# A change to a kernel

A Trainium2 kernel in raw Bass. Each change is traced through the code before it is run; then its result is given, and at the end why.

## The inputs

From the reference program:

~~~python
D_MODEL = 1024
BATCH = 1
SEQ = 256
DEPTH = 2
GRID_W = 64
CTX_LEN = 256
N_MIXERS = 4
DIFF_MIXER = 0
NA_MIXER = 1
GQA_MIXER = 2
CONV_MIXER = 3
HEAD_DIM = 64
ATTN_SCALE = HEAD_DIM ** -0.5
DIFF_HEADS = D_MODEL // (2 * HEAD_DIM)
NA_HEADS = D_MODEL // HEAD_DIM
NA_WR = 8
NA_WC = 16
NA_QC = 16
NA_KC = NA_QC + NA_WC
GQA_Q_HEADS = D_MODEL // HEAD_DIM
GQA_KV_HEADS = 4
GQA_GROUP = GQA_Q_HEADS // GQA_KV_HEADS
ROPE_THETA = 10000.0
Q_BLOCK = 128
CONV_WIDTH = 3
N_EXPERTS = 16
N_GROUPS = 4
GROUP_SIZE = N_EXPERTS // N_GROUPS
GROUP_SCORE_TOPK = 2
TOPK_GROUPS = 1
TOP_K = 2
EXPERT_FF = 512
NORM_EPS = 1e-6
NEG_INF = -1e30
kernel_name = 'hybrid_interleaved_diffusion_trunk_shared_router_moe'
_drawn_inputs = setup_inputs
def setup_inputs(seed: int = 0) -> dict:
    key = jax.random.key(seed)
    keys = iter(jax.random.split(key, 64))
    def nrm(shape, scale):
        return jax.random.normal(next(keys), shape, jnp.float32) * scale
    def gain(shape):
        return 1.0 + nrm(shape, 0.02)
    n_a, n_b, n_c, n_d = (len(range(m, DEPTH, N_MIXERS)) for m in range(N_MIXERS))
    d = D_MODEL
    fan = d ** -0.5
    return {
        'x': nrm((BATCH, SEQ, d), 1.0),
        'c': nrm((BATCH, d), 1.0),
        'ctx': nrm((BATCH, CTX_LEN, d), 1.0),
        'c_ctx': nrm((d,), 1.0),
        'ada_w': nrm((DEPTH, d, 6 * d), 0.5 * fan),
        'ada_b': nrm((DEPTH, 6 * d), 0.02),
        'norm1_g': gain((DEPTH, d)),
        'norm2_g': gain((DEPTH, d)),
        'final_norm_g': gain((d,)),
        'diff_w_qkv': nrm((n_a, d, 3 * d), fan),
        'diff_w_o': nrm((n_a, d, d), fan),
        'diff_lambda_q1': nrm((n_a, HEAD_DIM), 0.1),
        'diff_lambda_k1': nrm((n_a, HEAD_DIM), 0.1),
        'diff_lambda_q2': nrm((n_a, HEAD_DIM), 0.1),
        'diff_lambda_k2': nrm((n_a, HEAD_DIM), 0.1),
        'diff_subln_g': gain((n_a, 2 * HEAD_DIM)),
        'na_w_qkv': nrm((n_b, d, 3 * d), fan),
        'na_w_o': nrm((n_b, d, d), fan),
        'na_rpb': nrm((n_b, NA_HEADS, 2 * NA_WR - 1, 2 * NA_WC - 1), 0.1),
        'gqa_w_qkv': nrm((n_c, d, (GQA_Q_HEADS + 2 * GQA_KV_HEADS) * HEAD_DIM), fan),
        'gqa_w_o': nrm((n_c, GQA_Q_HEADS * HEAD_DIM, d), fan),
        'gqa_q_norm_g': gain((n_c, HEAD_DIM)),
        'gqa_k_norm_g': gain((n_c, HEAD_DIM)),
        'conv_w_in': nrm((n_d, d, 3 * d), fan),
        'conv_w': nrm((n_d, CONV_WIDTH, d), CONV_WIDTH ** -0.5),
        'conv_w_out': nrm((n_d, d, d), fan),
        'router_w': nrm((d, N_EXPERTS), fan),
        'router_bias': nrm((N_EXPERTS,), 0.01),
        'moe_w_gate': nrm((DEPTH, N_EXPERTS, d, EXPERT_FF), fan),
        'moe_w_up': nrm((DEPTH, N_EXPERTS, d, EXPERT_FF), fan),
        'moe_w_down': nrm((DEPTH, N_EXPERTS, EXPERT_FF, d), EXPERT_FF ** -0.5),
    }
def setup_inputs(seed=0):
    import zlib
    import numpy as np
    out = dict(_drawn_inputs(seed))
    spreads = {}
    factors = {'final_norm_g': 9.164, 'diff_subln_g': 3.757, 'na_rpb': 25.848}
    for name, (base, spread) in spreads.items():
        noise = np.random.default_rng([zlib.crc32(name.encode()), seed]).standard_normal(out[name].shape)
        drawn = base * np.exp(spread * noise) if base else spread * noise
        out[name] = jnp.asarray(drawn.astype(out[name].dtype))
    for name, factor in factors.items():
        out[name] = (out[name] * factor).astype(out[name].dtype)
    return out
~~~

## The kernel

This version passes the check below. Parts that the changes do not touch are left out, as marked.

~~~python
import math
from contextlib import ExitStack
import numpy as np
import concourse.bass as bass
from concourse import mybir
F32 = mybir.dt.float32
F32R = mybir.dt.float32r
I32 = mybir.dt.int32
ALU = mybir.AluOpType
ACT = mybir.ActivationFunctionType
X_AXIS = mybir.AxisListType.X
P = 128
D = 1024
KC = D // P
# ... lines 15 to 17 left out
TILES = (SEQ + CTX) // P
CTX_TILES = CTX // P
GRID_W = 64
# ... lines 21 to 29 left out
LAMBDA_INIT = 0.8 - 0.6 * math.exp(-0.3 * 0)
N_EXP, N_GRP = 16, 4
GRP = N_EXP // N_GRP
FF = 512
STRIP = 512
NEG = 1e30
NO_ROW = 100000
SLOTS = 32
# ... lines 38 to 48 stand in the diff
for _name, _n in CONST_PARTS:
    CONST_AT[_name] = (_at, _at + _n)
    _at += _n
CONST_COLS = _at
VEC_ROWS = {"c_ctx": (0, 8), "c": (8, 16), "norm1": (16, 32), "norm2": (32, 48), "subln": (48, 49)}
N_VEC = 49
def constants():
    t = np.zeros((P, CONST_COLS), np.float32)
    def put(name, a):
        lo, hi = CONST_AT[name]
        t[:, lo:hi] = a
    p = np.arange(P)
    put("ident", np.eye(P))
    mirrored = p // GRID_W * GRID_W + GRID_W - 1 - p % GRID_W
    put("mirror", mirrored[:, None] == p[None, :])
    put("before", p[:, None] < p[None, :])
# ... lines 65 to 70 stand in the diff
    put("dest", p[:, None] + P * np.arange(2 * TILES) + 1)
    tok = np.arange(SEQ)
    inv = (np.float32(ROPE_THETA) ** (-np.arange(HD // 4, dtype=np.float32) / np.float32(HD // 4))).astype(np.float32)
    row, col = (tok // GRID_W).astype(np.float32), (tok % GRID_W).astype(np.float32)
    ang = np.concatenate([row[:, None] * inv, col[:, None] * inv], -1).astype(np.float32)
    put("cos", np.cos(ang).reshape(2, P, 32).transpose(1, 0, 2).reshape(P, 64))
    put("sin", np.sin(ang).reshape(2, P, 32).transpose(1, 0, 2).reshape(P, 64))
    c = mirrored % GRID_W
    c0 = np.clip(c - NA_WC // 2, 0, GRID_W - NA_WC)[:, None]
    keys = np.arange(GRID_W)[None, :]
    valid = (keys >= c0) & (keys < c0 + NA_WC)
    put("valid", valid)
    put("invalid", np.where(valid, 0.0, -NEG))
    return t
def build_trunk(nc, x, c, ctx, c_ctx, ada_w, ada_b, norm1_g, norm2_g, final_norm_g, diff_w_qkv, diff_w_o,
# ... lines 86 to 88 left out
    with ExitStack() as stack:
        def sb(name, shape, dt=F32):
            return stack.enter_context(nc.sbuf_tensor(name, shape, dt))
        def sem(name):
            return stack.enter_context(nc.semaphore(name))
        def over(name, kb, shape, dt=F32):
            with ExitStack() as shared:
                if kb > 0:
                    shared.enter_context(nc.sbuf_tensor(f"below_{name}", [P, kb * 256], F32))
                return shared.enter_context(nc.sbuf_tensor(name, shape, dt))
# ... lines 99 to 114 left out
        moe = over("moe", H_KB, [P, KC * TILES * P])
# ... lines 116 to 119 left out
        sb("arena", [P, 256 * ARENA_KB])
        cst = sb("cst", [P, CONST_COLS])
        resid = sb("resid", [P, TILES, D])
        vec = sb("vec", [P, N_VEC])
        adab = sb("adab", [P, LAYERS * 48])
        cond = sb("cond", [P, KC, 32])
        mod = sb("mod", [P, LAYERS, 48, 2])
        mod_rows = sb("mod_rows", [96, P])
        rw = sb("rw", [P, KC, N_EXP])
        rbias = sb("rbias", [P, N_EXP])
        lam = sb("lam", [P, 8])
        subln = sb("subln", [P, 1])
        stat = sb("stat", [P, 4, 4 * DIFF_HEADS])
        att = sb("att", [P, 4, 8])
# ... lines 134 to 140 stand in the diff
        vec_rows = small_in[:, 0:P]
        adab_rows = small_in[:, P:2 * P]
        lam_in = small_in[:, 2 * P:2 * P + 4 * HD].rearrange("p (a b) -> p a b", b=HD)
        lam_products = small_in[:, 4 * P:4 * P + 2 * HD].rearrange("p (a b) -> p a b", b=HD)
        def tm(l, t):
            if l == 0:
                return tm_all[:, t]
            return tm_ctx[:, t] if t < CTX_TILES else tm_lat[:, t - CTX_TILES]
# ... lines 149 to 157 left out
        def moe_part(at, n):
            return moe[:, at:at + n]
        rt = moe_part(0, 1024).rearrange("p (i w) -> p i w", w=TILES * N_EXP)
        oh_slot = moe_part(1024, 2 * TILES * SLOTS).rearrange("p (q s) -> p q s", s=SLOTS)
        oh_blk = moe_part(1280, 4 * TILES * BLK_COLS).rearrange("p (i q s) -> p i q s", i=2, s=BLK_COLS)
        ones = moe_part(2080, P)
        blk_none = moe_part(1024, DG)
        blk_in = [moe_part(2208 + b * DG, DG) for b in range(2)]
        blk_inT = moe_part(2720, DG).rearrange("p (k s) -> p k s", s=SLOTS)
# ... lines 167 to 172 stand in the diff
        mod_dram = [nc.dram_tensor(f"mod_rows_{l}", [96, P], F32) for l in range(LAYERS)]
        def const(name, n=None):
            lo, hi = CONST_AT[name]
            return cst[:, lo:hi]
        ident = const("ident")
        s_small = sem("vectors_loaded")
        s_late = sem("late_vectors_loaded")
        s_whi, s_wlo = sem("weights_high"), sem("weights_low")
# ... lines 181 to 185 left out
        s_set = sem("fills_done")
# ... lines 187 to 191 left out
        s_v = sem("vector_steps")
# ... lines 193 to 268 left out
        for l in range(LAYERS):
# ... lines 270 to 274 left out
            def add(kind, j, entry, slot):
                index[kind, j] = len(plan_l)
                plan_l.append(entry + (slot,))
            def add_ada(a, slot):
                add("ada", a, (ada_w[a // ADA], a % ADA, s_ada, a + 1), slot)
            def add_qkv(g, slot):
                last = max(n for n, (gg, _) in enumerate(jobs) if gg == g)
                add("qkv", g, (QKV[l][0], g, s_qm[l], last + 1), slot)
            def add_wo(j):
                add("wo", j, (WO[l][0], j, s_wm[l], 2 * len(TILES_OF[l]) - 1 + j), j)
            if l == 0:
                for a, slot in enumerate((KT_STRIP, VAL_STRIP, 2, 1)):
                    add_ada(a, slot)
# ... lines 288 to 294 left out
                for a, slot in enumerate((0, 1, LATE_STRIP, LATE_STRIP + 1)):
                    add_ada(ADA_ATT + a, slot)
# ... lines 297 to 309 left out
        def before_in_slot(l, slot, j):
            return max((i for i in range(j) if strips[l][i][4] == slot), default=None)
        def expert_part(w, which):
            return expert_sets[:, which, w, :].rearrange("p (k n) -> p k n", n=D if w == 2 else STRIP)
        def gate_and_up(which, k, g):
            return expert_sets[:, which, 0:2, k * STRIP + g * FG:k * STRIP + (g + 1) * FG]
        def wait_strip(eng, l, j):
            slot = strips[l][j][4]
            eng.wait_ge(s_ld[slot], 16 * sum(entry[4] == slot for entry in sum(strips[:l], []) + strips[l][:j + 1]))
# ... lines 319 to 325 left out
        def split_weights(eng, l, p, half):
            g = qkv_jobs[l][[pos[0] for pos in qkv_pos[l]].index(p)][0]
            st = at[l]["qkv", g]
            number = HALF_STRIPS * l + 2 * p + half
            high = w_high[(2 * p + half) % 3][:]
            ks = slice(half * KC // 2, (half + 1) * KC // 2)
            if eng is nc.scalar:
                wait_strip(eng, l, st)
                if half == 1 and p > 0:
                    eng.wait_ge(s_half, 6 * l + p)
                elif p > 1:
                    first = [pos[0] for pos in qkv_pos[l]].index(p - 1)
                    eng.wait_ge(s_qm[l], first)
                eng.copy(high, strip(l, st)[:, ks]).then_inc(s_whi, 1)
            else:
                eng.wait_ge(s_whi, number + 1)
                eng.tensor_tensor(w_low[:, strips[l][st][4], ks], strip(l, st)[:, ks], high,
                                  ALU.subtract).then_inc(s_wlo, 1)
        def split_inputs(eng, l, s, half):
            ks, cols = slice(half * KC // 2, (half + 1) * KC // 2), slice(s * CTX, s * CTX + (CTX, SEQ)[s])
            number = sum(HALF_INPUTS[:l]) + 2 * s + half
            if eng is nc.scalar:
                for copied in (s_heA, s_heD):
                    eng.wait_ge(copied[l], s * KC // 2 + (half + 1) * KC // 4)
                eng.copy(x_high[:, ks, cols], hT[:, ks, cols]).then_inc(s_xhi, 1)
            else:
                eng.wait_ge(s_xhi, number + 1)
                eng.tensor_tensor(x_low[:, ks, cols], hT[:, ks, cols], x_high[:, ks, cols],
                                  ALU.subtract).then_inc(s_xlo, 1)
        STREAM_BANKS = [(0, 1, 2, 3), (2, 3, 6, 7)]
        def stream_in(eng, l, s):
            for half in range(2):
                j = 2 * half + (eng is nc.vector)
                eng.wait_ge(s_ht[l][s], j + 1)
                for c in range(2):
# ... lines 361 to 364 left out
                    if eng is nc.scalar:
                        eng.activation(dst, src, ACT.Identity, bias=shift, scale=scale).then_inc(s_heA[l], 1)
                    else:
                        eng.tensor_scalar(dst, src, scale, shift, ALU.mult, ALU.add).then_inc(s_heD[l], 1)
                split_inputs(eng, l, s, half)
# ... lines 370 to 384 left out
        N_QK = [sum(i is not None for i in qk_index[l]) for l in range(LAYERS)]
# ... lines 386 to 395 left out
        block = stack.enter_context(nc.Block())
        @block.sync
        def _(sp):
# ... lines 399 to 407 left out
            def load_strip(l, j):
                src, g, _, _, slot = strips[l][j]
                last = before_in_slot(l, slot, j)
                if last is not None:
                    _, _, used, value, _ = strips[l][last]
                    sp.wait_ge(used, value)
                sp.dma_start(strip(l, j), src.rearrange("(k p) n -> p k n", p=P)[:, :, g * STRIP:(g + 1) * STRIP]) \
                    .then_inc(s_ld[slot], 16)
# ... lines 416 to 421 left out
            for i, v in enumerate((diff_lambda_q1, diff_lambda_k1, diff_lambda_q2, diff_lambda_k2)):
                sp.dma_start(lam_in[:, i, :], v.broadcast_to([P, HD])).then_inc(s_late, 16)
            sp.dma_start(rbias[:], router_bias.partition_broadcast(P)).then_inc(s_late, 16)
            sp.dma_start(rw[:], router_w.rearrange("(k p) e -> p k e", p=P)).then_inc(s_late, 16)
            def load_rows(l, targets):
                for i, piece, s in targets:
                    src = bass.AP(mod_dram[l], (piece * KC * 2 + s) * P, [[0, P], [2 * P, KC], [1, P]])
# ... lines 429 to 436 left out
            sp.wait_ge(s_modD, 16)
            sp.wait_ge(s_qt[0], N_QK[0])
            for i in range(3):
                load_rows(0, [(2 * i + s, 2 + i, s) for s in range(2)])
                load_strip(0, late + 1 + i)
            for j in range(late + 4, len(strips[0])):
                load_strip(0, j)
            def expert_weights(l, w, e, which):
# ... lines 445 to 452 stand in the diff
                    expert_weights(l, w, e, which)
            def load_experts(l):
                for w, used, value in ((0, s_sc, len(units[l])), (1, s_sc, len(units[l])), (2, s_pv, len(units[l]))):
                    sp.wait_ge(used[l], value)
                    expert_weights(l, w, 1, 1)
                for w, used, value in ((0, s_wm, 2 * NT[l] - 1), (1, s_wm, 2 * NT[l])):
                    sp.wait_ge(used[l], value)
                    expert_weights(l, w, 2, 2)
                if l == 0:
                    sp.wait_ge(s_we[0], 2 * NT[0])
                    load_rows(0, [(s, 5, s) for s in range(2)])
                sp.wait_ge(s_hst[l], 16 * NT[l])
                sp.wait_ge(s_h2t[l], 2 * NT[l])
                expert_weights(l, 2, 2, 2)
                sp.wait_ge(s_idx[l], 1)
                with sp.Fori(0, (N_EXP - 4) // 3) as i:
                    for which in range(3):
# ... lines 470 to 476 stand in the diff
                    sp.sem_inc(s_turn_sp, 1)
                for m, t in enumerate(TILES_OF[l]):
                    if m >= 2:
                        sp.wait_ge(s_cb[l], m - 1)
                    for k in range(2):
                        src = y_dram[l][k * TILES * P + m * P:k * TILES * P + (m + 1) * P, :]
                        sp.dma_start(val[:, 2 * (m % 2) + k], src).then_inc(s_yl[l][m % 2], 16)
            for w, used, value in ((0, s_ada, 2 * ADA - 1), (1, s_ada, 2 * ADA), (2, s_adt, 2 * ADA)):
# ... lines 485 to 494 left out
            for par in range(2):
                for h in range(NA_HEADS):
                    src = bass.AP(na_rpb.tensor, h * RPB_H * RPB_W + (NA_WR - 1 - 2 - par) * RPB_W + NA_WC - GRID_W,
# ... lines 498 to 516 left out
        @block.gpsimd
        def _(pool):
# ... lines 519 to 523 left out
                pool.memset(dst, value).then_inc(s_set, 1)
                pool.wait_ge(s_set, fills[0])
            fill(cond[:], 0.0)
            for l in range(LAYERS):
                pool.wait_ge(s_lg[l], NT[l])
                fill(ones, 1.0)
                h_rows = h_dram[l][0:NT[l] * P].rearrange("n (g f) -> (n g) f", g=GROUPS)
                made = y_dram[l].rearrange("n (g f) -> (n g) f", g=GROUPS)
# ... lines 532 to 538 stand in the diff
                                            bass.IndirectOffsetOnAxis(ap=gather_idx[:, b:b + 1], axis=0),
                                            bounds_check=last_row, oob_is_err=False).then_inc(m_ga[l][b], 16)
                def scatter(b, src):
                    pool.indirect_dma_start(made, bass.IndirectOffsetOnAxis(ap=scatter_idx[:, b:b + 1], axis=0), src, None,
                                            bounds_check=last_made, oob_is_err=False).then_inc(m_sc[l][b], 16)
                pool.tensor_copy(gather_idx[:], slot_idx[:, 0:2]).then_inc(m_ix[l], 1)
                pool.wait_ge(m_ix[l], 2)
                pool.wait_ge(s_hst[l], 16 * NT[l])
# ... lines 547 to 550 left out
                pool.tensor_copy(scatter_idx[:, 1:2], slot_idx[:, 2 * BLK_COLS - 1:2 * BLK_COLS]).then_inc(m_ix[l], 1)
                pool.tensor_copy(scatter_idx[:, 0:1], slot_idx[:, 2 * BLK_COLS - 1:2 * BLK_COLS]).then_inc(m_ix[l], 1)
# ... lines 553 to 563 left out
                with pool.Fori(1, pairs) as j:
                    for b in range(2):
                        pool.wait_ge(m_xt[l], 2 * j + b + 1)
                        in_turn()
                        pool.tensor_copy(gather_idx[:, b:b + 1], slot_idx[:, bass.ds(2 * j + b + 2, 1)]).then_inc(m_ix[l], 1)
# ... lines 569 to 573 left out
                        pool.tensor_copy(scatter_idx[:, b:b + 1], slot_idx[:, bass.ds(2 * j + b + BLK_COLS - 2, 1)]) \
# ... lines 575 to 580 left out
                for b in range(2):
                    pool.wait_ge(m_sc[l][b], pairs * 16 + 16 * b)
                    in_turn()
                    pool.tensor_copy(scatter_idx[:, b:b + 1], slot_idx[:, bass.ds(2 * pairs + b + BLK_COLS - 2, 1)]) \
                        .then_inc(m_ix[l], 1)
                    pool.wait_ge(m_ix[l], 4 * pairs + b + 4)
                    in_turn()
                    pool.wait_ge(m_y[l], 2 * pairs + b)
                    in_turn()
                    scatter(b, blk_out[b])
                if l == 0:
# ... lines 592 to 594 left out
                    valid = const("valid").unsqueeze(1).to_broadcast([P, NA_HEADS * 6, GRID_W])
                    invalid = const("invalid").unsqueeze(1).to_broadcast([P, NA_HEADS * 6, GRID_W])
                    pool.tensor_tensor(table, table, valid, ALU.mult).then_inc(s_bias_done, 1)
                    pool.wait_ge(s_bias_done, 1)
                    pool.tensor_tensor(table, table, invalid, ALU.add).then_inc(s_bias_done, 1)
        @block.scalar
        def _(act):
# ... lines 602 to 627 left out
            for l in range(LAYERS):
# ... lines 629 to 652 left out
                last = None
                for n, (g, t) in enumerate(qkv_jobs[l]):
                    pos, job, is_last = qkv_pos[l][n]
                    if l == 1 and n == CTX_TILES:
                        stream_in(act, 1, 1)
                    if pos < 5 and job == (2 if pos == 0 else 1):
                        split_weights(act, l, pos + 1, 0)
                    if pos < 5 and is_last:
                        split_weights(act, l, pos + 1, 1)
                    if qkv_copy[l][n][0] == "act":
                        m = qk_index[l][n]
                        act.wait_ge(s_qm[l], n + 1)
                        if m is None:
# ... lines 666 to 672 left out
                    if last is not None:
                        copy_turned(*last)
                    last = (qk_index[l][n], g, t) if g < 4 else None
                    if l == 0 and n % 2 == 0:
                        copy_mod(ADA_QKV + n // 2)
                if last is not None:
                    copy_turned(*last)
# ... lines 680 to 762 left out
                        turned_out(m + 1)
                    if m >= 1:
                        norm2(m - 1)
                        store_h(m - 1)
                        turned_h(m - 1)
                norm2(NT[l] - 1)
                store_h(NT[l] - 1)
                turned_h(NT[l] - 1)
# ... lines 771 to 777 stand in the diff
                with act.Fori(0, pairs) as j:
                    act.activation(att[:, 0, 3:4], att[:, 0, 0:1], ACT.Silu)
                    for b in range(2):
                        act.wait_ge(m_gu[l], 2 * j + b + 1)
                        act.wait_ge(m_ac[l], 2 * j + b + 1)
                        act.activation(blk_silu, gate, ACT.Silu).then_inc(m_si[l], 1)
                        act.wait_ge(m_dn[l], 2 * j + b + 1)
                        act.wait_ge(m_sc[l][1 - b], 16 * j + 16)
                        copy_block_out(1 - b)
                act.wait_ge(m_dn[l], 2 * pairs + 1)
                act.wait_ge(m_sc[l][1], 16 * pairs + 16)
                copy_block_out(1)
                if l == 0:
                    for half in range(2):
                        split_weights(act, 1, 0, half)
# ... lines 793 to 803 left out
        @block.vector
        def _(dve):
            steps = [0]
            def step(ins):
                steps[0] += 1
                ins.then_inc(s_v, 1)
                dve.wait_ge(s_v, steps[0])
# ... lines 811 to 814 left out
            tt, ts, stt = dve.tensor_tensor, dve.tensor_scalar, dve.scalar_tensor_tensor
            step(dve.memset(plan[:, 0:1], 0))
# ... lines 817 to 819 left out
            def mean_square(dst, src, n):
                return ts(dst, src, 1.0 / n, EPS, ALU.mult, ALU.add)
            def sum_mod(a):
# ... lines 823 to 825 left out
                sync(dve.tensor_reduce(mod[:, a // ADA, 4 * j:4 * j + 4], part, X_AXIS, ALU.add), s_adr)
            def modulation(l, first, last):
                cols = slice(first * KC, last * KC)
                b = adab[:, 48 * l + first * KC:48 * l + last * KC].unsqueeze(2).to_broadcast([P, (last - first) * KC, 2])
                step(tt(mod[:, l, cols], mod[:, l, cols], b, ALU.add))
                for piece, gain in ((1, 16), (4, 32)):
                    if first <= piece < last:
                        g = vec[:, gain + 8 * l:gain + 8 * l + 8].unsqueeze(2).to_broadcast([P, KC, 2])
                        m = mod[:, l, piece * KC:(piece + 1) * KC]
                        step(stt(m, m, 1.0, g, ALU.add, ALU.mult))
# ... lines 836 to 841 left out
            def norm1(l, t):
# ... lines 843 to 846 left out
                ts(tm(l, t), resid[:, t], stat[:, 3, t:t + 1], None, ALU.mult).then_inc(s_xn[l], 1)
            def row(l, piece, t):
                s = int(t >= CTX_TILES)
                return rows[:, 2 * (piece % 3) + s if l == 0 else piece]
            def add_experts(l, m):
# ... lines 852 to 856 left out
                step(stt(y1, y2, wts[:, 1, m:m + 1], y1, ALU.mult, ALU.add))
                step(tt(y1, y1, row(l, 3, t), ALU.mult))
                sync(tt(resid[:, t], resid[:, t], y1, ALU.add), s_cb[l])
            for l in range(LAYERS):
# ... lines 861 to 869 left out
                if l == 0:
                    for half in range(2):
                        split_weights(dve, l, 0, half)
                    stream_in(dve, 0, 1)
                    dve.wait_ge(s_late, 16 * LATE_LOADS)
                    step(tt(lam_products, lam_in[:, 0::2, :], lam_in[:, 1::2, :], ALU.mult))
                    sync(dve.tensor_reduce(lam[:, 0:2], lam_products, X_AXIS, ALU.add), s_lam)
                    dve.wait_ge(s_lam_exp, 1)
                    step(tt(lam[:, 4:5], lam[:, 3:4], lam[:, 2:3], ALU.subtract))
                    sync(ts(lam[:, 5:6], lam[:, 4:5], -LAMBDA_INIT, None, ALU.add), s_lam)
                    sync(ts(subln[:], vec[:, 48:49], 1.0 - LAMBDA_INIT, None, ALU.mult), s_lam)
# ... lines 881 to 885 left out
                for n, (g, t) in enumerate(qkv_jobs[l]):
# ... lines 887 to 894 left out
                    pos, job, is_last = qkv_pos[l][n]
                    if pos < 5 and job == (2 if pos == 0 else 1):
                        split_weights(dve, l, pos + 1, 0)
                    if pos < 5 and is_last:
                        split_weights(dve, l, pos + 1, 1)
# ... lines 900 to 904 left out
                    cos = cst[:, lo:lo + 32].unsqueeze(1).to_broadcast([P, 16, 32])
                    lo = CONST_AT["sin"][0] + 32 * (t - CTX_TILES)
                    sin = cst[:, lo:lo + 32].unsqueeze(1).to_broadcast([P, 16, 32])
# ... lines 908 to 911 left out
                    step(stt(by_cos, src, scale, cos, ALU.mult, ALU.mult))
                    step(stt(by_sin, src, scale, sin, ALU.mult, ALU.mult))
# ... lines 914 to 916 left out
                    step(tt(dst[:, 0::2], by_cos[:, 0::2], by_sin[:, 1::2], ALU.subtract))
                    sync(tt(dst[:, 1::2], by_cos[:, 1::2], by_sin[:, 0::2], ALU.add), s_qeD[l])
                if l == 0:
                    sum_mod(ADA_ATT - 1)
                    def maxima(u):
# ... lines 922 to 926 left out
                        dve.tensor_reduce(att[:, u % 3, 0:2], ps[:, 2 * (u % 2):2 * (u % 2) + 2, 0:nk], X_AXIS, ALU.max,
                                          negate=True).then_inc(s_nm[0], 1)
                    def probs(u):
# ... lines 930 to 935 left out
                        step(ts(p1, p1, a[:, 7:8], lam[:, 5:6], ALU.mult, ALU.mult))
                        stt(p0, p0, a[:, 6:7], p1, ALU.mult, ALU.add).then_inc(s_pr, 1)
# ... lines 938 to 954 left out
                    def normalise_heads(m):
                        o = heads_out(0, m).rearrange("p (h d) -> p h d", d=2 * HD)
                        r = stat[:, 3, 8 * m:8 * m + 8].unsqueeze(2).to_broadcast([P, DIFF_HEADS, 2 * HD])
                        tt(o, o, r, ALU.mult).then_inc(s_on, 1)
                    normalise_heads(0)
                else:
                    dve.wait_ge(s_bias_done, 2)
                    def scale_out(u):
# ... lines 963 to 966 left out
                        ts(heads_out(1, t)[:, h * HD:(h + 1) * HD], ps[:, 5 + u % 2, 0:HD], att[:, u % 4, 3:4], None,
                           ALU.mult).then_inc(s_oe[1], 1)
                    for u, (t, h) in enumerate(units[1]):
# ... lines 970 to 973 left out
                        step(tt(loc, loc, bias[:, h, lo:lo + GRID_H].rearrange("p r c -> p (r c)"), ALU.add))
                        dve.tensor_reduce(a[:, 0:1], ps[:, u % 4], X_AXIS, ALU.max, negate=True).then_inc(s_nm[1], 1)
# ... lines 976 to 986 left out
                def add_out(m, hf):
# ... lines 988 to 991 left out
                    step(tt(ps[:, j % 2], ps[:, j % 2], row(l, 0, t)[:, cols], ALU.mult))
                    sync(tt(resid[:, t, cols], resid[:, t, cols], ps[:, j % 2], ALU.add), s_we[l])
                def norm2(m):
# ... lines 995 to 999 left out
                    step(stt(heads_out(l, t), resid[:, t], stat[:, 3, t:t + 1], row(l, 2, t), ALU.mult, ALU.mult))
                    sync(tt(heads_out(l, t), heads_out(l, t), row(l, 1, t), ALU.add), s_h[l])
# ... lines 1002 to 1013 left out
                def r3(i, a=nt, b=N_EXP, off=0):
                    return rt[:, i, off:off + a * b].rearrange("p (a b) -> p a b", b=b)
                dve.wait_ge(s_le[l], 1)
                step(ts(rt[:, 0, 0:w], rt[:, 0, 0:w], 1.0, None, ALU.add))
                step(dve.reciprocal(rt[:, 1, 0:w], rt[:, 0, 0:w]))
                rb = rbias[:].unsqueeze(1).to_broadcast([P, nt, N_EXP])
                step(tt(r3(2), r3(1), rb, ALU.add))
                sel = r3(2, nt * N_GRP, GRP)
                hi, lo = r3(3, nt * N_GRP, 2), r3(4, nt * N_GRP, 2)
                step(tt(hi, sel[:, :, 0:2], sel[:, :, 2:4], ALU.max))
                step(tt(lo, sel[:, :, 0:2], sel[:, :, 2:4], ALU.min))
                g5, g6, g7 = rt[:, 5, 0:nt * N_GRP], rt[:, 6, 0:nt * N_GRP], rt[:, 7, 0:nt * N_GRP]
                step(tt(g5.unsqueeze(2), hi[:, :, 0:1], hi[:, :, 1:2], ALU.max))
                step(tt(g6.unsqueeze(2), hi[:, :, 0:1], hi[:, :, 1:2], ALU.min))
                step(tt(g7.unsqueeze(2), lo[:, :, 0:1], lo[:, :, 1:2], ALU.max))
                step(tt(g6, g6, g7, ALU.max))
                step(tt(g5, g5, g6, ALU.add))
                def first_best(dst, src, rev, a, b, tmp):
                    mx = rt[:, 15, 0:a]
                    step(dve.tensor_reduce(mx, src, X_AXIS, ALU.max))
                    step(tt(tmp, src, mx.unsqueeze(2).to_broadcast([P, a, b]), ALU.is_equal))
                    step(tt(tmp, tmp, rev.unsqueeze(1).to_broadcast([P, a, b]), ALU.mult))
                    step(dve.tensor_reduce(mx, tmp, X_AXIS, ALU.max))
                    step(tt(dst, tmp, mx.unsqueeze(2).to_broadcast([P, a, b]), ALU.is_equal))
                first_best(r3(6, nt, N_GRP), r3(5, nt, N_GRP), const("rev_group"), nt, N_GRP, r3(7, nt, N_GRP))
                step(ts(g7, g6, NEG, -NEG, ALU.mult, ALU.add))
                s4 = r3(3, nt * N_GRP, GRP)
                step(tt(s4, sel, g6.unsqueeze(2).to_broadcast([P, nt * N_GRP, GRP]), ALU.mult))
                step(tt(s4, s4, g7.unsqueeze(2).to_broadcast([P, nt * N_GRP, GRP]), ALU.add))
                first_best(r3(8), r3(3), const("rev_expert"), nt, N_EXP, r3(4))
                step(stt(rt[:, 3, 0:w], rt[:, 8, 0:w], -3.0 * NEG, rt[:, 3, 0:w], ALU.mult, ALU.add))
                first_best(r3(9), r3(3), const("rev_expert"), nt, N_EXP, r3(4))
                step(dve.memset(rt[:, 10 + w // (TILES * N_EXP), w % (TILES * N_EXP):w % (TILES * N_EXP) + N_EXP], 0.0))
                sync(tt(rt[:, 10, 0:w], rt[:, 8, 0:w], rt[:, 9, 0:w], ALU.add), s_ch[l])
                w4 = rt[:, 4:6, 0:w]
                step(tt(w4, rt[:, 8:10, 0:w], rt[:, 1, 0:w].unsqueeze(1).to_broadcast([P, 2, w]), ALU.mult))
                step(dve.tensor_reduce(wts[:, :, 0:nt], w4.rearrange("p i (a b) -> p i a b", b=N_EXP), X_AXIS, ALU.add))
                step(tt(rt[:, 6, 0:nt], wts[:, 0, 0:nt], wts[:, 1, 0:nt], ALU.add))
                step(dve.reciprocal(rt[:, 7, 0:nt], rt[:, 6, 0:nt]))
                step(tt(wts[:, :, 0:nt], wts[:, :, 0:nt], rt[:, 7, 0:nt].unsqueeze(1).to_broadcast([P, 2, nt]), ALU.mult))
                dve.wait_ge(s_rk[l], 1)
                def rounded(dst, src, off):
# ... lines 1056 to 1067 stand in the diff
                step(stt(rt[:, 2, 0:w], full, -float(SLOTS), rank, ALU.mult, ALU.add))
                step(tt(r3(3), r3(3), base.unsqueeze(1).to_broadcast([P, nt, N_EXP]), ALU.add))
                for k in range(2):
                    step(tt(w4, rt[:, 2:4, 0:w], rt[:, 8 + k, 0:w].unsqueeze(1).to_broadcast([P, 2, w]), ALU.mult))
                    step(dve.tensor_reduce(rt[:, 13:15, nt * k:nt * (k + 1)],
                                           w4.rearrange("p i (a b) -> p i a b", b=N_EXP), X_AXIS, ALU.add))
                Q = 2 * nt
                slot = const("slot").unsqueeze(1).to_broadcast([P, Q, SLOTS])
                tt(oh_slot[:, 0:Q], slot, rt[:, 13, 0:Q].unsqueeze(2).to_broadcast([P, Q, SLOTS]), ALU.is_equal).then_inc(s_oh[l], 1)
                blk = const("block").unsqueeze(1).to_broadcast([P, Q, BLK_COLS])
                step(tt(oh_blk[:, 0, 0:Q], blk, rt[:, 14, 0:Q].unsqueeze(2).to_broadcast([P, Q, BLK_COLS]), ALU.is_equal))
                here = oh_blk[:, 0, 0:Q].rearrange("p (k m) s -> p k m s", m=nt)
                rows_to = oh_blk[:, 1, 0:Q].rearrange("p (k m) s -> p k m s", m=nt)
                dest = const("dest").rearrange("p (k m) -> p k m", m=TILES)[:, :, 0:nt]
# ... lines 1082 to 1099 stand in the diff
                dve.sem_inc(m_ac[l], 1)
                dve.sem_inc(m_at[l], 1)
                dve.wait_ge(m_ga[l][0], 16)
                turn_block_in(0)
                with dve.Fori(0, pairs) as j:
                    for b in range(2):
                        dve.wait_ge(m_ga[l][1 - b], 16 * j + 16 + 16 * b)
                        dve.wait_ge(m_gu[l], 2 * j + b + 1)
# ... lines 1108 to 1110 left out
                        tt(blk_act, up, blk_silu, ALU.mult).then_inc(m_ac[l], 1)
# ... lines 1112 to 1114 left out
                if l == 0:
                    for half in range(2):
                        split_weights(dve, 1, 0, half)
# ... lines 1118 to 1127 left out
            for m, t in enumerate(TILES_OF[1]):
                stt(heads_out(1, t), resid[:, t], stat[:, 3, t:t + 1], rows[:, 4], ALU.mult, ALU.mult).then_inc(s_fin, 1)
        @block.tensor
        def _(pe):
            def turn(dst, src, rows_n=P):
                return pe.transpose(dst, src, ident[0:rows_n, 0:rows_n])
            def turn_mirrored(dst, src):
                return pe.matmul(dst, src, const("mirror"), start=True, stop=True)
# ... lines 1136 to 1164 left out
            for l in range(LAYERS):
# ... lines 1166 to 1189 left out
                for n, (g, t) in enumerate(qkv_jobs[l]):
# ... lines 1191 to 1201 left out
                    pos, job, is_last = qkv_pos[l][n]
                    half_strip = HALF_STRIPS * l + 2 * pos
                    for k in range(KC):
                        half = k // (KC // 2)
                        if k % (KC // 2) == 0:
                            if pos == 0:
                                pe.wait_ge(s_xlo, sum(HALF_INPUTS[:l]) + 2 * (t // CTX_TILES) + half + 1)
                            if job == 0:
                                pe.wait_ge(s_wlo, half_strip + half + 1)
                        tok = slice(t * P, (t + 1) * P)
                        high = w_high[(2 * pos + half) % 3][:, k % (KC // 2), :]
# ... lines 1213 to 1219 left out
                    if n >= 1 and qk_index[l][n - 1] is not None:
# ... lines 1221 to 1232 left out
                if qk_index[l][-1] is not None:
# ... lines 1234 to 1372 left out
                both = rt[:, 10:12, :].rearrange("p i w -> p (i w)")
                pe.matmul(ps[:, 4, 0:w + N_EXP], const("before"), both[:, 0:w + N_EXP], start=True, stop=False)
                for j in range(nt):
                    later = both[:, j * N_EXP:(j + 1) * N_EXP].unsqueeze(1).to_broadcast([P, nt - j, N_EXP])
# ... lines 1377 to 1380 left out
                for q in range(2 * nt):
                    for g in range(GROUPS):
                        mm = pe.matmul(ps[g * SLOTS:(g + 1) * SLOTS, 4, P:P + 2 * BLK_COLS].rearrange("p (i s) -> p i s", i=2),
# ... lines 1384 to 1386 left out
                def block_products(bank, n_out, lhs_T, n_chunks, weights):
                    for k in range(n_chunks):
                        for g in range(GROUPS):
                            mm = pe.matmul(ps[g * SLOTS:(g + 1) * SLOTS, bank, 0:n_out], lhs_T[:, k, :], weights(k, g),
                                           start=(k == 0), stop=(k == n_chunks - 1), skip_group_check=True)
                    return mm
                def gates_ups(i, which):
                    pe.wait_ge(m_xt[l], i + 1)
                    pe.wait_ge(m_ac[l], i + 1)
                    block_products(0, 2 * FG, blk_inT, KC, lambda k, g: gate_and_up(which, k, g)).then_inc(m_gu[l], 1)
                def downs(i, which):
                    pe.wait_ge(m_at[l], i + 2)
                    pe.wait_ge(m_y[l], i + 1)
                    down = expert_part(2, which)
                    block_products(5, DG, blk_actT, FF // P, lambda k, g: down[:, k, g * DG:(g + 1) * DG]).then_inc(m_dn[l], 1)
                def loaded(ws, which, nth):
# ... lines 1403 to 1409 stand in the diff
                loaded((0, 1), 0, 1)
                gates_ups(0, 0)
                with pe.If(1 < end):
                    loaded((2,), 0, 1)
# ... lines 1414 to 1424 stand in the diff
                        loaded((2,), which, nth)
                        pe.sem_inc(s_turn_pe, 1)
# ... lines 1427 to 1436 stand in the diff
                    pe.matmul(ps[0:SLOTS, 7, 0:SLOTS], ident[:, 0:SLOTS], ident[:, 0:SLOTS], start=True, stop=True) \
                        .then_inc(count[l], 1)
                pe.wait_ge(m_ac[l], 2 * pairs + 1)
                pe.wait_ge(m_y[l], 2 * pairs + 1)
_INS = ["x", "c", "ctx", "c_ctx", "ada_w", "ada_b", "norm1_g", "norm2_g", "final_norm_g", "diff_w_qkv", "diff_w_o",
        "diff_lambda_q1", "diff_lambda_k1", "diff_lambda_q2", "diff_lambda_k2", "diff_subln_g",
        "na_w_qkv", "na_w_o", "na_rpb", "router_w", "router_bias", "moe_w_gate", "moe_w_up", "moe_w_down"]
def kernel(**inputs):
# ... lines 1445 to 1448 left out
    for name in _INS + ["consts"]:
        a = constants() if name == "consts" else np.ascontiguousarray(inputs[name])
# ... lines 1451 to 1456 left out
~~~

## The check

Each version is built for the chip and then run in the instruction-level simulator with its race detector on. The run must end, and the outputs must be finite and agree with the reference within bounds. A version can fail by a data race, a semaphore race, a deadlock, NaN or inf, wrong values, a read of memory that it has not written, or a refusal by the build. The simulator fills memory that was never written with NaN and refuses most reads of bytes that still belong to an earlier tile.

## Change 1, to the kernel above

~~~diff
--- before.py
+++ after.py
@@ -38,11 +38,12 @@
 GROUPS = P // SLOTS
 MAX_BLOCKS = N_EXP + (2 * (SEQ + CTX) - N_EXP) // SLOTS
 BLK_COLS = MAX_BLOCKS + 3
+FIXED = 3
 ROUND = 1.5 * 2.0 ** 23
 SET_KB = (0, 48, 96)
 H_KB, R_KB, ARENA_KB = 144, 160, 184
 TILES_OF = [list(range(TILES)), list(range(CTX_TILES, TILES))]
-CONST_PARTS = [("ident", P), ("mirror", P), ("before", P), ("slot", SLOTS), ("half", 1), ("block", BLK_COLS), ("rev_expert", N_EXP),
+CONST_PARTS = [("ident", P), ("mirror", P), ("before", P), ("slot", SLOTS), ("half", 1), ("block", BLK_COLS), ("sort", N_EXP), ("rev_expert", N_EXP),
                ("rev_group", N_GRP), ("token", TILES), ("dest", 2 * TILES), ("cos", 2 * 32), ("sin", 2 * 32),
                ("valid", GRID_W), ("invalid", GRID_W)]
 CONST_AT, _at = {}, 0
@@ -65,6 +66,7 @@
     put("slot", np.broadcast_to(np.arange(SLOTS), (P, SLOTS)))
     put("half", (p // SLOTS)[:, None] - GROUPS)
     put("block", np.broadcast_to(np.arange(BLK_COLS), (P, BLK_COLS)))
+    put("sort", np.broadcast_to(np.where(np.arange(N_EXP) < FIXED, 1e5 * (FIXED - np.arange(N_EXP)), N_EXP - 1.0 - np.arange(N_EXP)), (P, N_EXP)))
     put("rev_expert", np.broadcast_to(N_EXP - np.arange(N_EXP), (P, N_EXP)))
     put("rev_group", np.broadcast_to(N_GRP - np.arange(N_GRP), (P, N_GRP)))
     put("token", p[:, None] + P * np.arange(TILES) + 1)
@@ -134,7 +136,7 @@
         zeros = cond[:, 0, 2:2 + N_EXP]
         wts = sb("wts", [P, 2, TILES])
         slot_idx = sb("slot_idx", [P, 2 * BLK_COLS], I32)
-        plan = sb("plan", [1, 2 + N_EXP], I32)
+        plan = sb("plan", [1, 2 + 2 * N_EXP], I32)
         gather_idx = sb("gather_idx", [P, 2], I32)
         scatter_idx = sb("scatter_idx", [P, 2], I32)
         ps = stack.enter_context(nc.psum_tensor("ps", [P, 8, 512], F32))
@@ -167,6 +169,8 @@
         blk_silu, blk_act = moe_part(2976, FG), moe_part(3104, FG)
         blk_actT = moe_part(3232, FG).rearrange("p (k s) -> p k s", s=SLOTS)
         blk_out = [moe_part(3360 + b * DG, DG) for b in range(2)]
+        ahead = moe_part(2720, N_EXP * N_EXP).rearrange("p (e j) -> p e j", j=N_EXP)
+        by_expert = moe_part(2720 + N_EXP * N_EXP, N_EXP * N_EXP).rearrange("p (e j) -> p e j", j=N_EXP)
         slot_tab = rt[:, 0:2, :].rearrange("p i w -> p (i w)")[:, 0:2 * BLK_COLS]
         h_dram = [nc.dram_tensor(f"h_rows_{l}", [TILES * P, D], F32).ap() for l in range(LAYERS)]
         y_dram = [nc.dram_tensor(f"expert_rows_{l}", [2 * TILES * P, D], F32).ap() for l in range(LAYERS)]
@@ -445,8 +449,9 @@
                 w_dram = (moe_w_gate, moe_w_up, moe_w_down)[w][l].rearrange("e (p k) n -> e p k n", p=P)
                 sp.dma_start(expert_part(w, which), w_dram[bass.ds(e, 1)].rearrange("a p k n -> p (a k) n")) \
                     .then_inc(m_wl[which][w], 16)
-            def later_expert(l, e, which):
-                blocks = sp.value_load(plan[0:1, bass.ds(e - 2, 1)], min_val=1, max_val=MAX_BLOCKS)
+            def later_expert(l, nth, which):
+                blocks = sp.value_load(plan[0:1, bass.ds(nth - 2, 1)], min_val=1, max_val=MAX_BLOCKS)
+                e = sp.value_load(plan[0:1, bass.ds(nth + 2 + N_EXP, 1)], min_val=0, max_val=N_EXP - 1)
                 for w, used in enumerate((m_gu, m_gu, m_dn)):
                     sp.wait_ge(used[l], blocks + (w == 2))
                     sp.sem_inc(s_turn_sp, 1)
@@ -470,7 +475,7 @@
                         later_expert(l, 3 * i + 3 + which, which)
                 later_expert(l, N_EXP - 1, 0)
                 return (sp.value_load(plan[0:1, N_EXP - 1:N_EXP], min_val=1, max_val=MAX_BLOCKS),
-                        sp.value_load(plan[0:1, N_EXP + 1:], min_val=N_EXP // 2, max_val=(MAX_BLOCKS + 1) // 2))
+                        sp.value_load(plan[0:1, N_EXP + 1:N_EXP + 2], min_val=N_EXP // 2, max_val=(MAX_BLOCKS + 1) // 2))
             def load_expert_rows(l, pairs):
                 for b in range(2):
                     sp.wait_ge(m_sc[l][b], pairs * 16 + 16 + 16 * b)
@@ -532,7 +537,7 @@
                 pool.memset(moe_part(2208, 2 * DG), 0.0).then_inc(m_ix[l], 1)
                 pool.wait_ge(m_ix[l], 1)
                 pool.wait_ge(s_idx[l], 1)
-                pairs = pool.value_load(plan[0:1, N_EXP + 1:], min_val=N_EXP // 2, max_val=(MAX_BLOCKS + 1) // 2)
+                pairs = pool.value_load(plan[0:1, N_EXP + 1:N_EXP + 2], min_val=N_EXP // 2, max_val=(MAX_BLOCKS + 1) // 2)
                 last_row, last_made = pool.to_reg(GROUPS * NT[l] * P - 1), pool.to_reg(GROUPS * 2 * TILES * P - 1)
                 def gather(b):
                     pool.indirect_dma_start(blk_in[b], None, h_rows,
@@ -771,7 +776,7 @@
                 act.wait_ge(s_lg[l], NT[l])
                 act.activation(rt[:, 0, 0:NT[l] * N_EXP], ps[:, 6, 0:NT[l] * N_EXP], ACT.Exp, scale=-1.0).then_inc(s_le[l], 1)
                 act.wait_ge(s_idx[l], 1)
-                pairs = act.value_load(plan[0:1, N_EXP + 1:], min_val=N_EXP // 2, max_val=(MAX_BLOCKS + 1) // 2)
+                pairs = act.value_load(plan[0:1, N_EXP + 1:N_EXP + 2], min_val=N_EXP // 2, max_val=(MAX_BLOCKS + 1) // 2)
                 def copy_block_out(b):
                     act.copy(blk_out[b], ps[:, 5, 0:DG]).then_inc(m_y[l], 1)
                 gate = ps[:, 0, 0:FG]
@@ -1056,12 +1061,15 @@
                     step(ts(dst, src, 1.0 / SLOTS, off, ALU.mult, ALU.add))
                     step(ts(dst, dst, ROUND, None, ALU.add))
                 total = ps[:, 4, w:w + N_EXP]
-                nb, cum, base = rt[:, 5, 0:N_EXP], rt[:, 6, 0:N_EXP], rt[:, 7, 0:N_EXP]
+                nb, base, key = rt[:, 12, 0:N_EXP], rt[:, 7, 0:N_EXP], rt[:, 6, 0:N_EXP]
+                step(stt(key, total, float(N_EXP), const("sort"), ALU.mult, ALU.add))
+                step(tt(ahead, key.unsqueeze(1).to_broadcast([P, N_EXP, N_EXP]), key.unsqueeze(2).to_broadcast([P, N_EXP, N_EXP]),
+                        ALU.is_gt))
                 off = (SLOTS - 1) / (2 * SLOTS)
                 rounded(nb, total, off)
                 step(ts(nb, nb, -ROUND, 1.0, ALU.add, ALU.max))
-                step(dve.tensor_tensor_scan(cum, nb, zeros, 0.0, ALU.add, ALU.add))
-                step(tt(base, cum, nb, ALU.subtract))
+                step(tt(by_expert, ahead, nb.unsqueeze(1).to_broadcast([P, N_EXP, N_EXP]), ALU.mult))
+                step(dve.tensor_reduce(base, by_expert, X_AXIS, ALU.add))
                 rank, full = ps[:, 4, 0:w], rt[:, 3, 0:w]
                 rounded(full, rank, -off)
                 step(ts(full, full, -ROUND, None, ALU.add))
@@ -1082,18 +1090,30 @@
                 step(tt(rows_to, here, dest.unsqueeze(3).to_broadcast([P, 2, nt, BLK_COLS]), ALU.mult))
                 token = const("token")[:, 0:nt].unsqueeze(1).unsqueeze(3)
                 tt(here, here, token.to_broadcast([P, 2, nt, BLK_COLS]), ALU.mult).then_inc(s_oh[l], 1)
+                pos, order, blocks, cum = (moe[0:1, 3232 + i * N_EXP:3232 + (i + 1) * N_EXP] for i in range(4))
+                is_at, part_of = (t[0:1] for t in (ahead, by_expert))
+                def bcast(row, axis):
+                    return row.unsqueeze(axis).to_broadcast([1, N_EXP, N_EXP])
+                step(dve.tensor_reduce(pos, is_at, X_AXIS, ALU.add))
+                step(tt(is_at, bcast(pos, 1), bcast(const("block")[0:1, 0:N_EXP], 2), ALU.is_equal))
+                step(tt(part_of, is_at, bcast(nb[0:1], 1), ALU.mult))
+                step(dve.tensor_reduce(blocks, part_of, X_AXIS, ALU.add))
+                step(tt(part_of, is_at, bcast(const("block")[0:1, 0:N_EXP], 1), ALU.mult))
+                step(dve.tensor_reduce(order, part_of, X_AXIS, ALU.add))
+                step(dve.tensor_tensor_scan(cum, blocks, zeros[0:1], 0.0, ALU.add, ALU.add))
                 half_n = rt[0:1, 8, 0:1]
-                step(ts(half_n, cum[0:1, N_EXP - 1:], 0.5, 0.25, ALU.mult, ALU.add))
+                step(ts(half_n, cum[:, N_EXP - 1:], 0.5, 0.25, ALU.mult, ALU.add))
                 step(ts(half_n, half_n, ROUND, None, ALU.add))
                 step(ts(half_n, half_n, -ROUND, None, ALU.add))
-                step(dve.tensor_copy(plan[:, 1:1 + N_EXP], cum[0:1]))
-                step(dve.tensor_copy(plan[:, 1 + N_EXP:], half_n))
+                step(dve.tensor_copy(plan[:, 1:1 + N_EXP], cum))
+                step(dve.tensor_copy(plan[:, 1 + N_EXP:2 + N_EXP], half_n))
+                step(dve.tensor_copy(plan[:, 2 + N_EXP:], order))
                 dve.wait_ge(s_tab[l], 1)
                 tab = ps[:, 4, P:P + 2 * BLK_COLS]
                 step(ts(slot_tab, tab, 0.0, float(NO_ROW), ALU.is_equal, ALU.mult))
                 step(ts(slot_tab, slot_tab, const("half"), None, ALU.add))
                 sync(stt(slot_idx[:], tab, float(GROUPS), slot_tab, ALU.mult, ALU.add), s_idx[l])
-                pairs = dve.value_load(plan[0:1, N_EXP + 1:], min_val=N_EXP // 2, max_val=(MAX_BLOCKS + 1) // 2)
+                pairs = dve.value_load(plan[0:1, N_EXP + 1:N_EXP + 2], min_val=N_EXP // 2, max_val=(MAX_BLOCKS + 1) // 2)
                 up = ps[:, 0, FG:2 * FG]
                 def turn_block_in(b):
                     dve.transpose(blk_inT, blk_in[b].rearrange("p (j k) -> p k j", k=KC)).then_inc(m_xt[l], 1)
@@ -1403,7 +1423,7 @@
                     for w in ws:
                         pe.wait_ge(m_wl[which][w], 16 * (nth + l * len(range(which, N_EXP, 3))))
                 pe.wait_ge(s_idx[l], 1)
-                pairs = pe.value_load(plan[0:1, N_EXP + 1:], min_val=N_EXP // 2, max_val=(MAX_BLOCKS + 1) // 2)
+                pairs = pe.value_load(plan[0:1, N_EXP + 1:N_EXP + 2], min_val=N_EXP // 2, max_val=(MAX_BLOCKS + 1) // 2)
                 n = pe.value_load(plan[0:1, N_EXP:N_EXP + 1], min_val=N_EXP, max_val=MAX_BLOCKS)
                 end = pe.value_load(plan[0:1, 1:2], min_val=1, max_val=MAX_BLOCKS)
                 pe.sem_inc(m_dn[l], 1)
@@ -1414,11 +1434,12 @@
                     with pe.Fori(1, end) as i:
                         gates_ups(i, 0)
                         downs(i - 1, 0)
-                def expert(e, which, nth, last, last_nth):
-                    first = pe.value_load(plan[0:1, bass.ds(e, 1)], min_val=1, max_val=MAX_BLOCKS)
-                    end = pe.value_load(plan[0:1, bass.ds(e + 1, 1)], min_val=1, max_val=MAX_BLOCKS)
+                def block_end(e):
+                    return pe.value_load(plan[0:1, bass.ds(e + 1, 1)], min_val=1, max_val=MAX_BLOCKS)
+                def expert(first, end, which, nth, last, last_nth, e_next=None):
                     loaded((0, 1), which, nth)
                     gates_ups(first, which)
+                    end_next = None if e_next is None else block_end(e_next)
                     loaded((2,), last, last_nth)
                     downs(first - 1, last)
                     with pe.If(first + 1 < end):
@@ -1427,10 +1448,13 @@
                         with pe.Fori(first + 1, end) as i:
                             gates_ups(i, which)
                             downs(i - 1, which)
+                    return end_next
                 with pe.Fori(0, (N_EXP - 1) // 3) as three:
-                    expert(3 * three + 1, 1, three + 1, 0, three + 1)
-                    expert(3 * three + 2, 2, three + 1, 1, three + 1)
-                    expert(3 * three + 3, 0, three + 2, 2, three + 1)
+                    end_0 = pe.value_load(plan[0:1, bass.ds(3 * three + 1, 1)], min_val=1, max_val=MAX_BLOCKS)
+                    end_1 = block_end(3 * three + 1)
+                    end_2 = expert(end_0, end_1, 1, three + 1, 0, three + 1, 3 * three + 2)
+                    end_3 = expert(end_1, end_2, 2, three + 1, 1, three + 1, 3 * three + 3)
+                    expert(end_2, end_3, 0, three + 2, 2, three + 1)
                 loaded((2,), 0, (N_EXP + 2) // 3)
                 downs(n - 1, 0)
                 for count in (m_gu, m_dn):
~~~

### Trace

1. Hunks in order.
- Constants: adds `FIXED = 3`, a 16-column const part "sort", and its values.
- `plan` grows from [1,18] to [1,34] I32.
- New views: `ahead` at moe columns 2720..2976 and `by_expert` at 2976..3232.
- SP: `later_expert` takes a position `nth` and loads the expert id from `plan[nth+18]`.
- SP, Pool, ACT, DVE, PE: `plan[0:1, N_EXP + 1:]` becomes the single element 17.
- DVE: `nb` moves to rt row 12, `key` sits in row 6, `base` in row 7. `base` comes from a comparison matrix instead of a scan.
- DVE: after the one-hots, partition 0 computes `pos, order, blocks, cum` at moe 3232..3296 and fills `plan`.
- PE: `expert` receives its first and end blocks; end values are loaded ahead.

2. Sizes. MAX_BLOCKS = 16 + (1024-16)//32 = 47 and BLK_COLS = 50. The moe map is rt 0..1024, oh_slot 1024..1280, oh_blk 1280..2080, ones 2080..2208, blk_in 2208..2720, blk_inT 2720..2976, blk_silu and blk_act 2976..3232, blk_actT 3232..3360. The offsets 2720, 2976 and 3104 fix DG at 256 and FG at 128. The new scratch lies exactly over blk_inT, blk_silu/blk_act and the first 64 columns of blk_actT.

3. Space. The arena is 188416 bytes per partition and resid 16384. CONST_COLS is now 771, so cst is 3084. The other printed tensors are vec 196, adab 384, cond 1024, mod 768, mod_rows 512, rw 512, rbias 64, lam 32, subln 4, stat 512, att 128, wts 32, slot_idx 400, plan 136, and two index tiles of 8. Together with cst these make 7804, so the total is 212604. Against about 212,800 (the Trainium skill's SBUF page gives about 208 KiB usable on trn2) about 200 bytes remain. Rounded up to 32 bytes per tensor, the small ones sum to 7968 and the total is 212768, still just under. A 64-byte rounding would give 213056, over the limit. Lines 116 to 119 are not printed. Growth is 64 bytes in each of two tensors; it fits at 32-byte padding, with a small risk left.

4. Can the new scratch race with other users of moe? Inside a layer, ACT writes blk_silu only after `act.wait_ge(s_idx[l], 1)`, and DVE signals `s_idx` after the whole chain. blk_inT, blk_act and blk_actT are written by DVE itself, later. PE reads blk_inT after `m_xt`. Pool's memset covers 2208..2720 only, ending where `ahead` begins. Before the chain, DVE waits `s_le`, which ACT raises after `s_lg[l] >= NT`. Pool and ACT already write 0..1024 and 2080..2720 on that same `s_lg`. In layer 1, the last layer-0 reads of blk_inT and blk_actT are by PE, whose layer-1 logits come later on its queue. The other `over` tensors at this address are left out. The printed users close it.

5. Row 12 of rt. Is it free? PE's `both = rt[:, 10:12, :]` excludes 12. The router memset lands in row 11 (w = 64) or row 10 columns 32..48 (w = 32). Rows 13 and 14 hold slot and block sums, and row 15 holds maxima. The loop over k writes `w4`, rows 4 and 5, so the old row 5 would lose `nb` before the late `tt(part_of, is_at, bcast(nb[0:1], 1), ALU.mult)`; row 12 survives. Row 6's earlier uses, the g6 mask and the weight sum, are stepped before `s_rk`. Row 7's reciprocal was consumed as well.

6. Key values. An expert gets at most 512 tokens, so 16·total is at most 8192. Experts 0, 1, 2 add 3e5, 2e5, 1e5, which keeps them first and in that order. The others add 12 down to 0, less than 16, so ties break by id. All keys are distinct and exact in fp32. `stt(key, total, ...)` has one PSUM input and one SBUF input, within the VectorE limit of one PSUM tensor. It reads bank 4 after `dve.wait_ge(s_rk[l], 1)` and before DVE raises the completing `s_oh`. The full PE wait is omitted, but `rank` is still read in this same stretch of the old code.

7. Orientation. `ahead[e,j] = key[j] > key[e]`. `by_expert` multiplies by nb[j], and the reduction over j gives the number of blocks before e, which is `base`. Example: nb = 3, 2, 1 for experts 0, 1, 2 gives base 0, 3, 5. Then `r3(3) + base` makes block numbers in sorted order. Every write is wrapped in `step`, which waits its own completion. This matters because the VectorE page says DRAIN does not make a same-engine read-after-write safe.

8. Partition-0 chain. `pos[e]` = sum of ahead[e,:], the rank 0..15. Then `is_at[i,e] = (pos[e] == i)`: `bcast(pos, 1)` varies along the last axis and the iota with axis 2 along the middle. `blocks[i]` is nb of the expert at place i and `order[i]` is its id. The scan adds zeros and gives `cum`. The preceding `tt(here, ...)` carries `s_oh`, not `s_v`, and touches oh_blk only; the step count is undisturbed. `zeros` is part of `cond`, filled with 0.0, and was read the same way by the replaced scan. `pos`, `order`, `blocks` and `cum` are each written before being read. `plan[2+16:]` is 16 wide and matches `order`; the float-to-int copies hold whole numbers. `half_n` with total 47: 23.75 rounds to 24; with 46: 23.25 rounds to 23.

9. SP. For nth = 3, `plan[1]` = cum[0], the end of place 0, whose set 0 is to be refilled. The id is `plan[21]` = order[3]. Middle: nth = 8 reads plan[6] = cum[5] and plan[26]. Last: nth = 15 reads plan[13] = cum[12] and plan[33], the last column. Places 0, 1, 2 were preloaded with experts 0, 1, 2, which step 6 keeps there. The load follows `sp.wait_ge(s_idx[l], 1)`, and DVE steps the `order` copy before raising `s_idx`. Could layer 1's `plan` write overtake layer 0's reads? The id is read before the weight DMA on the same queue, PE waits `m_wl` for those weights, and layer 1's router comes after those products. Ordered.

10. PE. three = 0: end_0 = plan[1], end_1 = plan[2], end_2 = `block_end(2)` = plan[3], end_3 = `block_end(3)` = plan[4]. Ranges are [c0,c1), [c1,c2), [c2,c3). three = 2: plan[7] to plan[10]. three = 4: plan[13] to plan[16] = n, and the trailing `downs(n - 1, 0)` fits. `end_next` is loaded before `pe.If` opens, so it is defined on both branches. Four loads per body replace six; perhaps register demand falls on PE. It rises by one per `later_expert` on SP; the register limit is not stated.

11. Could sorting starve a wait? Weight waits count places (`nth` and `which`), unchanged; every nb is at least 1 through `ALU.max`, so each place has a block. Semaphore increments are unchanged in number. Gathers and scatters go by block column, and the one-hot uses the same `base`.

12. Weighing. No fault was found. The riskiest new access is the `ahead`/`by_expert` scratch over block buffers, closed by `act.wait_ge(s_idx[l], 1)` and DVE's own order. What remains is the tight SBUF total and the unprinted aliases at that address. The forecast is a pass.

Verdict before the run: it passes the check (chance of passing: 87 in 100).

### Result

The version passed the check. It also gave the right result on a Trainium2 chip.

## Why change 1 passed

A near version failed with a data race:

~~~text
RaceCondition: Single-core race (core 0)
WRITE(moe) without proper synchronization with prior op WRITE(moe) which is Pool instruction #7, but this WRITE is only synchronized with Pool instructions through #6.
Prior Instruction I-681 :  PL Memset wait:S[fills_done]>=2 out=[dt.float32@moe_set+2208:[[4096, 128], [1, 512]]] mode=Const constant=0  update:S[block_indices_0]++1
Current Instruction I-2809 : DVE TensorTensor wait:S[vector_steps]>=156 out=[dt.float32@moe_set+2208:[[4096, 128], [1, 256]]] in=[dt.float32@moe_set+384:[[4096, 128], [0, 16], [1, 16]], dt.float32@moe_set+384:[[4096, 128], [1, 16], [0, 16]]] op=AluOpType.is_gt  update:S[vector_steps]++1
~~~

From that version to this one:

~~~diff
--- before.py
+++ after.py
@@ -170,6 +170,6 @@
         blk_actT = moe_part(3232, FG).rearrange("p (k s) -> p k s", s=SLOTS)
         blk_out = [moe_part(3360 + b * DG, DG) for b in range(2)]
-        ahead = moe_part(2208, N_EXP * N_EXP).rearrange("p (e j) -> p e j", j=N_EXP)
-        by_expert = moe_part(2208 + N_EXP * N_EXP, N_EXP * N_EXP).rearrange("p (e j) -> p e j", j=N_EXP)
+        ahead = moe_part(2720, N_EXP * N_EXP).rearrange("p (e j) -> p e j", j=N_EXP)
+        by_expert = moe_part(2720 + N_EXP * N_EXP, N_EXP * N_EXP).rearrange("p (e j) -> p e j", j=N_EXP)
         slot_tab = rt[:, 0:2, :].rearrange("p i w -> p (i w)")[:, 0:2 * BLK_COLS]
         h_dram = [nc.dram_tensor(f"h_rows_{l}", [TILES * P, D], F32).ap() for l in range(LAYERS)]
@@ -1062,5 +1062,5 @@
                     step(ts(dst, dst, ROUND, None, ALU.add))
                 total = ps[:, 4, w:w + N_EXP]
-                nb, base, key = rt[:, 5, 0:N_EXP], rt[:, 7, 0:N_EXP], rt[:, 6, 0:N_EXP]
+                nb, base, key = rt[:, 12, 0:N_EXP], rt[:, 7, 0:N_EXP], rt[:, 6, 0:N_EXP]
                 step(stt(key, total, float(N_EXP), const("sort"), ALU.mult, ALU.add))
                 step(tt(ahead, key.unsqueeze(1).to_broadcast([P, N_EXP, N_EXP]), key.unsqueeze(2).to_broadcast([P, N_EXP, N_EXP]),
@@ -1091,5 +1091,5 @@
                 token = const("token")[:, 0:nt].unsqueeze(1).unsqueeze(3)
                 tt(here, here, token.to_broadcast([P, 2, nt, BLK_COLS]), ALU.mult).then_inc(s_oh[l], 1)
-                pos, order, blocks, cum = (moe[0:1, 2720 + i * N_EXP:2720 + (i + 1) * N_EXP] for i in range(4))
+                pos, order, blocks, cum = (moe[0:1, 3232 + i * N_EXP:3232 + (i + 1) * N_EXP] for i in range(4))
                 is_at, part_of = (t[0:1] for t in (ahead, by_expert))
                 def bcast(row, axis):
~~~

The easiest place to break was the new scratch, because Pool already fills columns 2080 to 2720 of `moe` in the same stretch of the layer. Pool runs `pool.memset(moe_part(2208, 2 * DG), 0.0)` once the logits are counted, ahead of `pool.wait_ge(s_idx[l], 1)`, and no printed line makes DVE wait for it before the comparison. With DG = 256 the fill covers 2208 to 2720.

The line that keeps it right is `ahead = moe_part(2720, N_EXP * N_EXP)`, which starts where the fill ends. `by_expert` follows at 2976 to 3232, and the four rows at 3232 to 3296. The other block-loop writers there come later: ACT writes `blk_silu` after `act.wait_ge(s_idx[l], 1)`, and DVE writes `blk_inT`, `blk_act` and `blk_actT` itself after its chain.

The near version had `ahead` at 2208. Its message names I-681, the Memset of 512 columns at `moe_set+2208`, and I-2809, the `is_gt` TensorTensor on 256 columns there, synchronized with Pool only through #6 while the fill is #7. Moving `ahead` to 2720 meant moving `pos` off 2720 too, or the two would overlap. The third differing line, which moves `nb` from row 5 of `rt` to row 12, has no part in this race: in row 5, `nb` would be overwritten by the `w4` writes before its last read.

The deciding rule, two engines writing the same bytes need an order, comes from the message, and the architecture page says engines synchronize only through semaphores. The chip effect of the near version is not run.

The trace in hindsight. Step 4 decided it: "Pool's memset covers 2208..2720 only, ending where `ahead` begins".

False, step 4: "Pool and ACT already write 0..1024". ACT's printed write is `rt[:, 0, 0:NT[l] * N_EXP]`, columns 0 to 64 in layer 0 and 0 to 32 in layer 1.

False, step 11: "Semaphore increments are unchanged in number". The diff drops five `step` calls and adds fifteen, so `s_v` gets ten more per layer, each awaited by its own `step`.

Step 4 left the unprinted aliases of `moe` open, step 3 the SBUF total and step 10 registers; its "register demand falls on PE" was a guess. The clean build and run settle these for this version.

To carry over. When new scratch is laid over a shared buffer, list every engine's reads and writes of those columns, fills that run early included, and find the wait that orders each one or show that the column ranges are disjoint.
